# A change to a kernel

A Trainium2 kernel in raw Bass. Each change is traced through the code before it is run; then its result is given, and at the end why.

## The inputs

From the reference program:

~~~python
D_MODEL = 1024
BATCH = 1
SEQ = 512
DEPTH = 1
CHUNK = 64
Q_BLOCK = 128
ROPE_THETA = 500000.0
NORM_EPS = 1e-6
A_HEADS = 8
A_HEAD_DIM = 64
IDX_HEADS = 8
IDX_DIM = 64
TOPK_KEYS = 256
B_HEADS = 4
B_QK_DIM = 64
B_V_DIM = 2 * B_QK_DIM
ROT_DIM = A_HEAD_DIM // 4
N_EXPERTS = 32
TOP_EXPERTS = 4
D_EXPERT = 1024
SWIGLU_LIMIT = 7.0
SWIGLU_ALPHA = 1.702
MOE_BLOCK = 128
SPLITS = (A_HEADS * A_HEAD_DIM,
          A_HEAD_DIM,
          A_HEAD_DIM,
          IDX_HEADS * IDX_DIM,
          IDX_DIM,
          IDX_HEADS,
          B_HEADS * 2 * B_QK_DIM,
          B_HEADS * 2 * B_QK_DIM,
          B_HEADS * B_V_DIM)
D_IN = sum(SPLITS)
SPLIT_OFFSETS = np.cumsum(SPLITS)[:-1].tolist()
D_MIX = A_HEADS * A_HEAD_DIM + B_HEADS * B_V_DIM
kernel_name = 'hybrid_dsa_diffattn_moe_block'
_drawn_inputs = setup_inputs
def setup_inputs(seed: int = 0) -> dict:
    key = jax.random.key(seed)
    ks = jax.random.split(key, 24)
    f32 = jnp.float32
    L = DEPTH
    nrm = lambda k, shape, scale: jax.random.normal(k, shape, f32) * scale
    gain = lambda k, shape: 1.0 + 0.02 * jax.random.normal(k, shape, f32)
    x = jax.random.normal(ks[0], (BATCH, SEQ, D_MODEL), f32)
    offsets = jax.random.randint(ks[1], (BATCH, 1), 0, 4096) * CHUNK
    positions = (offsets + jnp.arange(SEQ)[None, :]).astype(jnp.int32)
    return {
        'x': x,
        'positions': positions,
        'g_attn': gain(ks[2], (L, D_MODEL)),
        'w_in': nrm(ks[3], (L, D_MODEL, D_IN), D_MODEL ** -0.5),
        'g_qa': gain(ks[4], (L, A_HEAD_DIM)),
        'g_ka': gain(ks[5], (L, A_HEAD_DIM)),
        'g_idx_k': gain(ks[6], (L, IDX_DIM)),
        'lambda_q1': nrm(ks[7], (L, B_QK_DIM), 0.1),
        'lambda_k1': nrm(ks[8], (L, B_QK_DIM), 0.1),
        'lambda_q2': nrm(ks[9], (L, B_QK_DIM), 0.1),
        'lambda_k2': nrm(ks[10], (L, B_QK_DIM), 0.1),
        'g_qb': gain(ks[11], (L, B_QK_DIM)),
        'g_kb': gain(ks[12], (L, B_QK_DIM)),
        'g_subln': gain(ks[13], (L, B_V_DIM)),
        'w_o': nrm(ks[14], (L, D_MIX, D_MODEL), D_MIX ** -0.5),
        'g_ffn': gain(ks[15], (L, D_MODEL)),
        'w_router': nrm(ks[16], (L, D_MODEL, N_EXPERTS), D_MODEL ** -0.5),
        'b_router': nrm(ks[17], (L, N_EXPERTS), 0.01),
        'w_gu': nrm(ks[18], (L, N_EXPERTS, D_MODEL, 2 * D_EXPERT), D_MODEL ** -0.5),
        'b_gu': nrm(ks[19], (L, N_EXPERTS, 2 * D_EXPERT), 0.02),
        'w_down': nrm(ks[20], (L, N_EXPERTS, D_EXPERT, D_MODEL), D_EXPERT ** -0.5),
        'b_down': nrm(ks[21], (L, N_EXPERTS, D_MODEL), 0.02),
    }
def setup_inputs(seed=0):
    import zlib
    import numpy as np
    out = dict(_drawn_inputs(seed))
    spreads = {}
    factors = {'g_qa': 4.275,
     'g_ka': 6.712,
     'lambda_k2': 12.84,
     'b_gu': 5.723,
     'b_down': 6.583,
     'b_router': 3.193,
     'g_kb': 2.79}
    for name, (base, spread) in spreads.items():
        noise = np.random.default_rng([zlib.crc32(name.encode()), seed]).standard_normal(out[name].shape)
        drawn = base * np.exp(spread * noise) if base else spread * noise
        out[name] = __import__('jax').numpy.asarray(drawn.astype(out[name].dtype))
    for name, factor in factors.items():
        out[name] = (out[name] * factor).astype(out[name].dtype)
    return out
~~~

## The kernel

This version passes the check below. Parts that the changes do not touch are left out, as marked.

~~~python
import math
from contextlib import ExitStack
import numpy as np
import concourse.bass as bass
from concourse import mybir
ALU = mybir.AluOpType
ACT = mybir.ActivationFunctionType
AX = mybir.AxisListType
F32 = mybir.dt.float32
F32R = mybir.dt.float32r
BF16 = mybir.dt.bfloat16
I32 = mybir.dt.int32
U32 = mybir.dt.uint32
P = 128
SEQ, D = 512, 1024
T = SEQ // P
KD = D // P
# ... lines 18 to 24 left out
E, TOPE, DE = 32, 4, 1024
# ... lines 26 to 50 left out
def make_plan():
# ... lines 52 to 63 left out
    def product_of(n):
        if not 0 <= n < len(units):
            return None
        t, j = units[n]
        if j < 8:
# ... lines 69 to 75 stand in the diff
        if n < len(units):
            t, j = units[n]
# ... lines 78 to 131 left out
def number(kinds, count=lambda st: 1):
    at, out = 0, {}
    for st in PLAN:
        if st[0] in kinds:
            out[st] = at
            at += count(st)
    out["all"] = at
    return out
def turns_in(st):
# ... lines 141 to 148 stand in the diff
HEADED = [u for u in range(len(ITEMS)) if has_heads(u)]
NORMED = [u for u in HEADED if CHUNKS[ITEMS[u][0]][0] != "iq"]
N_TOPK_SCORES = HI * (T - 1)
NG, ND = KD, KD // 2
# ... lines 153 to 158 stand in the diff
          lambda_q2, lambda_k2, g_qb, g_kb, g_subln, w_o, g_ffn, w_router, b_router,
          w_gu, b_gu, w_down, b_down, out):
    with ExitStack() as ctx:
        at = {"free": 16512}
        def place(name, shape, dt, offset=None):
            size = int(np.prod(shape[1:])) * mybir.dt.size(dt)
            size = -(-size // 32) * 32
            if offset is None:
                offset = at["free"]
                at["free"] += size
            return nc.alloc_sbuf_tensor_at(name, shape, dt, offset=offset).ap()
        def sem(name):
            return ctx.enter_context(nc.semaphore(name))
# ... lines 172 to 179 left out
        WR = place("WR", [P, 4, 1024], F32)
# ... lines 181 to 195 left out
        yB = y[:, 512:1024].rearrange("p (h d) -> p h d", h=HB)
        xres = WR[:, 1, :]
# ... lines 198 to 204 stand in the diff
        wraw = [place(f"wraw{s}", [P, 2048], F32, offset=base + 8192 * s if s < 6 else o_qb + 66560 + 8192 * (s - 6))
                for s in range(RAW)]
        bgs = place("bgs", [2 * E, 3072], F32R, offset=o_qb)
        bg_raw = place("bg_raw", [2 * E, 3072], F32, offset=o_qb + 12288)
        aT = place("aT", [P, 2, KD, P], F32R, offset=o_qb + 16384)
        xT = place("xT", [P, 2, KD, P], F32R, offset=o_qb + 24576)
        acts = place("acts", [P, 3, 1024], F32, offset=o_qb + 32768)
        xg1 = place("xg1", [P, D], F32, offset=o_qb + 45056)
        ysb = place("ysb", [P, D], F32, offset=o_qb + 50176)
        xg0 = place("xg0", [P, D], F32, offset=o_qb + 54272)
# ... lines 215 to 222 stand in the diff
        one = place("one", [P, T, TOPE, E], F32, offset=o_qb + 58368)
        onek = place("onek", [P, T, TOPE, E], F32, offset=o_qb + 60416)
        gden = place("gden", [P, T, E], F32, offset=o_qb + 62464)
        kef = place("kef", [P, T, E], F32, offset=o_qb + 62976)
        ident = place("ident", [P, P], F32)
# ... lines 228 to 233 stand in the diff
        posf = place("posf", [P, T], F32)
        ang = place("ang", [P, T, HALF], F32)
# ... lines 236 to 241 stand in the diff
        ss = place("ss", [P, 5, 8], F32)
        rstd = place("rstd", [P, 5, 8], F32)
# ... lines 244 to 250 left out
        rl = place("rl", [P, 16], F32)
        tss = place("tss", [P, 4], F32)
# ... lines 253 to 258 stand in the diff
        gate = place("gate", [P, T, TOPE], F32)
        gsum = place("gsum", [P, T], F32)
        iota = place("iota", [P, P], F32)
# ... lines 262 to 272 left out
        cmax = place("cmax", [P, 1], F32)
        cnt = place("cnt", [P, 1], I32)
        pick = place("pick", [2 * E, E + 1], F32)
        assert at["free"] <= nc.sbuf_usable_end, at["free"]
        ps = ctx.enter_context(nc.psum_tensor("ps", [P, 8, 512], F32))
        S_BANK, TP_BANK, ACC, OB, OA = 0, 2, 4, 6, 7
        GU, DN, TP = 0, 4, 6
# ... lines 280 to 285 stand in the diff
        gf_in = sem("gf_in")
        const = sem("const")
        pool_step = sem("pool_step")
        dve_step = sem("dve_step")
# ... lines 290 to 325 left out
        x1_ok = sem("x1_ok")
        x1_sq = sem("x1_sq")
# ... lines 328 to 333 stand in the diff
        gates_in = sem("gates_in")
        gates_exp = sem("gates_exp")
# ... lines 336 to 341 stand in the diff
        landed = [sem(f"landed{s}") for s in range(RAW)]
        chunk_hi = sem("chunk_hi")
        chunk_lo = sem("chunk_lo")
        chunk_used = sem("chunk_used")
        slots_ok = sem("slots_ok")
        pick_ok = sem("pick_ok")
        idx_ps = sem("idx_ps")
        idx_ok = sem("idx_ok")
        gates_ok = sem("gates_ok")
        gate_ps = sem("gate_ps")
        gslot_ok = sem("gslot_ok")
        ohd_ok = sem("ohd_ok")
        passed_ok = sem("passed_ok")
# ... lines 355 to 365 left out
        act_ok = sem("act_ok")
# ... lines 367 to 369 left out
        yrow_ok = sem("yrow_ok")
        scattered = sem("scattered")
        round_step = sem("round_step")
# ... lines 373 to 440 left out
        def tbank(g):
            return ps[:, TP_BANK + g % 2, :]
        def wait_bank(eng, g):
            if g >= 2:
                eng.wait_ge(turn_read[g % 2], g // 2)
        def wait_turns(eng, g):
            eng.wait_ge(turn_read[0], (g + 1) // 2)
            eng.wait_ge(turn_read[1], g // 2)
        def through(st):
            return TURN[st] + turns_in(st)
# ... lines 451 to 465 left out
        def is0(r):
            return isinstance(r, int) and r == 0
        def after(eng, s, value):
            if not (isinstance(value, int) and value <= 0):
                eng.wait_ge(s, value)
# ... lines 471 to 480 left out
        def done(r, e, c):
            return PER_ROUND * r + chunk_no(e, c) + 1
        def chunk_src(e, c):
            if c < NG:
# ... lines 485 to 493 stand in the diff
            after(eng, chunk_lo, PER_ROUND * r + n - RAW + 1)
            eng.dma_start(w if c < NG else w.rearrange("p (j n) -> p j n", j=2), chunk_src(e, c)) \
               .then_inc(landed[n % RAW], 16)
        def split_hi(act, r, e, c):
            n = chunk_no(e, c)
            act.wait_ge(landed[n % RAW], 16 * (PER_ROUND // RAW * r + n // RAW + 1))
            after(act, chunk_used, PER_ROUND * r + n - HL + 1)
            act.activation(whl[:, n % HL, 0, :], wraw[n % RAW], ACT.Copy).then_inc(chunk_hi, 1)
        def split_lo(eng, r, e, c):
            n = chunk_no(e, c)
            eng.wait_ge(chunk_hi, done(r, e, c))
# ... lines 505 to 510 stand in the diff
                    one_round(r)
                eng.nop()
        block = ctx.enter_context(nc.Block())
        @block.sync
        def _(sp):
            for t in range(T):
                sp.dma_start(xs[:, t, :], x[0, rows_of(t), :]).then_inc(x_in[t], 16)
            for m in range(4 * (WO + 2)):
                c, q = m // 4, m % 4
                if m >= 4:
                    sp.wait_ge(w_lo, m - 3)
# ... lines 522 to 528 left out
                if m == 3:
                    for dst, row in small:
                        sp.dma_start(dst, row, allow_slow_non_contiguous=True).then_inc(small_in, 16)
            sp.wait_ge(values_ok, HB + HA)
            sp.dma_start(GF, bc(g_ffn)).then_inc(gf_in, 16)
            sp.wait_ge(w_lo, 4 * (WO + 2))
            for t in range(T):
                if t >= 1:
                    sp.wait_ge(logit_ps, t)
                if t == T - 1:
                    sp.wait_ge(score_ps, SCORE["all"])
                    for h in range(2):
                        sp.dma_start(bg_raw[E * h:E * h + E, 0:2 * DE], b_gu[0]).then_inc(bg_in, 16)
                        sp.dma_start(bg_raw[E * h:E * h + E, 2 * DE:3 * DE], b_down[0]).then_inc(bg_in, 16)
                sp.dma_start(xres, x[0, rows_of(t), :]).then_inc(xres_in, 16)
# ... lines 544 to 546 left out
                sp.wait_ge(x1_ok, t + 1)
                sp.dma_start(out[0, rows_of(t), :], x1).then_inc(rows_out, 16)
                sp.wait_ge(h2_ok, t + 1)
                sp.dma_start(hd[rows_of(t), :], h2).then_inc(rows_out, 16)
            for c in range(6, NG):
                load_chunk(sp, 0, 0, c)
            def stream(r):
                for e, c in chunks():
                    if not is0(r) or chunk_no(e, c) >= RAW:
# ... lines 556 to 561 stand in the diff
            def link(ins):
                steps[0] += 1
                ins.then_inc(pool_step, 1)
                pool.wait_ge(pool_step, steps[0])
# ... lines 566 to 591 left out
            for st in PLAN:
# ... lines 593 to 596 left out
                elif st[0] == "norm" and st[1] in NORMED:
# ... lines 598 to 600 left out
                    pool.tensor_tensor(view, view, gain_of(u), ALU.mult).then_inc(gained, 1)
# ... lines 602 to 618 left out
                elif st[0] == "post_mean":
                    pool.wait_ge(x1_mean, st[1] + 1)
# ... lines 621 to 628 stand in the diff
            def gather(r, j):
                pool.wait_ge(idx_ok, E * r + j + 1)
                after(pool, xT_ps, 2 * E * r + 2 * max(j - 1, 0))
                if not is0(r):
                    pool.tensor_tensor(passed[:, j:j + 1], zero, zero, ALU.add).then_inc(passed_ok, 1)
                pool.indirect_dma_start(xg[j % 2], None, hd, bass.IndirectOffsetOnAxis(ap=idx[:, j:j + 1], axis=0),
                                        bounds_check=SEQ - 1, oob_is_err=False).then_inc(gathered[j % 2], 16)
            def scatter(r, e):
                pool.wait_ge(yrow_ok, E * r + e + 1)
                after(pool, scattered, 16 * (E * r + e))
                if not is0(r):
                    pool.tensor_tensor(passed[:, E + e:E + e + 1], zero, zero, ALU.add).then_inc(passed_ok, 1)
                pool.indirect_dma_start(out[0], bass.IndirectOffsetOnAxis(ap=idx[:, e:e + 1], axis=0),
                                        ysb, None, bounds_check=SEQ - 1, oob_is_err=False,
                                        compute_op=ALU.add).then_inc(scattered, 16)
            def pool_round(r):
                gather(r, 0)
                gather(r, 1)
                for i in range(E + 2):
                    if i >= 2:
# ... lines 649 to 662 stand in the diff
                   .then_inc(x_sum, 1)
            for st in PLAN:
# ... lines 665 to 759 left out
                elif kind == "mix_b":
# ... lines 761 to 765 left out
                    else:
                        st_y = ("turn_y", t - 1)
                        act.wait_ge(turned, through(st_y))
# ... lines 769 to 790 left out
                elif kind == "biases":
                    act.wait_ge(bg_ok, 1)
                    act.activation(bgs, bg_raw, ACT.Copy).then_inc(bg_hi, 1)
                elif kind == "post_norm" and st[1] == T - 1:
                    act.wait_ge(acc_ps, T)
                    split_hi(act, 0, 0, 0)
                elif kind == "post":
# ... lines 798 to 826 stand in the diff
                act.activation(sel_gu, pick[:, e:e + 1].to_broadcast([2 * E, P]), ACT.Copy).then_inc(pick_ok, 1)
            def pick_dn(r, e):
                after(act, down_bias_mm, E * r + e)
                act.activation(sel_dn, pick[:, e:e + 1].to_broadcast([2 * E, P]), ACT.Copy).then_inc(sel_ok, 1)
            def turn_x_hi(r, j):
                after(act, chunk_used, PER_ROUND * r if j == 0 else done(r, j - 1, NG - 1))
                for b in range(2):
                    act.wait_ge(xT_ps, 2 * E * r + 2 * j + b + 1)
                    act.activation(xT[:, 0, 4 * b:4 * b + 4, :],
# ... lines 836 to 845 stand in the diff
                act.wait_ge(chunk_used, done(r, e, NG - 1))
                after(act, act_ok, E * r + e)
                act.activation(acts[:, 0, :].rearrange("p (a n) -> p a n", a=2), ps[:, GU:GU + 2, :], ACT.Sigmoid,
                               scale=ALPHA).then_inc(sig_ok, 1)
            def y_rows(r, e):
# ... lines 851 to 861 stand in the diff
                    split_hi(act, 0, 0, 2)
                    split_hi(act, 0, 0, 3)
                turn_x_hi(r, 0)
                for c in range(HL if is0(r) else 0, NG):
                    split_hi(act, r, 0, c)
                    if c == 5:
# ... lines 868 to 877 stand in the diff
                        if c == 4:
                            turn_a_hi(r, i - 1)
# ... lines 880 to 886 left out
                    for c in range(NG, NCH - 1):
                        split_hi(act, r, i - 1, c)
                    sigmoid(r, i)
# ... lines 890 to 900 stand in the diff
        @block.vector
        def _(dve):
            steps = [0]
            def link(ins):
                steps[0] += 1
                ins.then_inc(dve_step, 1)
                dve.wait_ge(dve_step, steps[0])
            dve.wait_ge(x_sum, T)
            dve.tensor_scalar(ss[:, 4, 0:T], ss[:, 3, 0:T], 1.0 / D, EPS, ALU.mult, ALU.add).then_inc(x_mean, 1)
            for st in PLAN:
                kind = st[0]
                if kind == "turn_h":
                    k, g = st[1], TURN[st]
                    dve.wait_ge(hi_ok, SPLIT[st] + 1)
                    dve.scalar_tensor_tensor(out=HT[:, 1, k, :], in0=tbank(g), scalar=gcol[:, k:k + 1],
                                             in1=HT[:, 0, k, :].bitcast(F32), op0=ALU.mult,
                                             op1=ALU.subtract).then_inc(turn_read[g % 2], 1)
# ... lines 918 to 921 left out
                elif kind == "sums":
# ... lines 923 to 929 left out
                    if u in NORMED:
# ... lines 931 to 938 left out
                        dve.tensor_scalar(ss[:, k % 4, 0:n], ss[:, k % 4, 0:n], 1.0 / HD, EPS, ALU.mult,
                                          ALU.add).then_inc(summed, 1)
# ... lines 941 to 1024 left out
                elif kind == "mix_b":
# ... lines 1026 to 1028 left out
                    dve.tensor_scalar(ss[:, 4, 0:HB], ss[:, 4, 0:HB], 1.0 / (2 * HD), EPS, ALU.mult,
                                      ALU.add).then_inc(yss, 1)
# ... lines 1031 to 1046 left out
                elif kind == "setup":
# ... lines 1048 to 1060 left out
                    dve.tensor_scalar(cyc, cyc, -1.0, math.pi / 2, ALU.mult, ALU.add).then_inc(angles, 1)
                    link(dve.tensor_tensor(lamv[:, 0:2, :], lamv[:, 0:2, :], lamv[:, 2:4, :], ALU.mult))
                    dve.tensor_reduce(lams[:, 2:4], lamv[:, 0:2, :], AX.X, ALU.add).then_inc(lam_in, 1)
# ... lines 1064 to 1066 left out
                    link(dve.tensor_tensor(lams[:, 4:5], lams[:, 1:2], lams[:, 0:1], ALU.subtract))
                    link(dve.tensor_scalar(lams[:, 4:5], lams[:, 4:5], -LAM_INIT, None, ALU.add))
# ... lines 1069 to 1074 stand in the diff
                       .then_inc(bg_ok, 1)
                    dve.wait_ge(bg_hi, 1)
                    dve.tensor_tensor(bgs[E:2 * E, :], bg_raw[E:2 * E, :], bgs[E:2 * E, :].bitcast(F32),
                                      ALU.subtract).then_inc(bg_ok, 1)
                elif kind == "post":
# ... lines 1080 to 1084 left out
                    dve.tensor_tensor(x1.rearrange("p (a n) -> p a n", a=2), ps[:, ACC:ACC + 2, :],
                                      xres.rearrange("p (a n) -> p a n", a=2), ALU.add).then_inc(x1_ok, 1)
# ... lines 1087 to 1091 left out
                elif kind == "post_norm":
                    t = st[1]
                    dve.wait_ge(x1_root, t + 1)
                    if t == 0:
# ... lines 1096 to 1137 stand in the diff
                                       .to_broadcast([P, T * TOPE, E]), ALU.mult))
                link(dve.tensor_reduce(gden, onek.rearrange("p t k e -> p t e k"), AX.X, ALU.add))
                for n in range(3):
                    ins = dve.tensor_copy(tokg[:, :, 0:E, n], gden)
                    if n == 2:
                        ins.then_inc(gates_ok, 1)
# ... lines 1144 to 1149 stand in the diff
                   .then_inc(idx_ok, 1)
            def slot_gates(r, j):
                dve.wait_ge(gate_ps, E * r + j + 1)
                dve.tensor_reduce(gslot[:, j:j + 1], gates_ps(j), AX.X, ALU.add) \
                   .then_inc(gslot_ok, 1)
            def turn_x_lo(r, j):
                for b in range(2):
                    dve.wait_ge(xT_hi, 2 * E * r + 2 * j + b + 1)
                    dve.tensor_tensor(xT[:, 1, 4 * b:4 * b + 4, :],
                                      ps[:, TP + b, :].rearrange("p (k n) -> p k n", k=4),
                                      xT[:, 0, 4 * b:4 * b + 4, :].bitcast(F32), ALU.subtract) \
                       .then_inc(xT_lo, 1)
# ... lines 1162 to 1170 stand in the diff
                dve.tensor_scalar(acts[:, 1, :].rearrange("p (a n) -> p a n", a=2), ps[:, GU + 2:GU + 4, :],
                                  LIMIT + 1.0, 1.0 - LIMIT, ALU.min, ALU.max).then_inc(lin_ok, 1)
            def activate(r, e):
                dve.wait_ge(sig_ok, E * r + e + 1)
                dve.wait_ge(lin_ok, E * r + e + 1)
                dve.scalar_tensor_tensor(out=acts[:, 1, :], in0=acts[:, 0, :], scalar=SIG_TOP, in1=acts[:, 1, :],
                                         op0=ALU.min, op1=ALU.mult).then_inc(prod_ok, 1)
                dve.wait_ge(prod_ok, E * r + e + 1)
                after(dve, aT_ps, 2 * E * r + 2 * e)
                dve.scalar_tensor_tensor(out=acts[:, 2, :].rearrange("p (a n) -> p a n", a=2),
                                         in0=ps[:, GU:GU + 2, :], scalar=LIMIT,
                                         in1=acts[:, 1, :].rearrange("p (a n) -> p a n", a=2),
                                         op0=ALU.min, op1=ALU.mult).then_inc(act_ok, 1)
            def dve_round(r):
                if not is0(r):
# ... lines 1186 to 1210 stand in the diff
                    for c in range(NG, NCH - 1):
                        split_lo(dve, r, i - 1, c)
# ... lines 1213 to 1215 left out
                    lin(r, i)
                    if i + 1 < E:
# ... lines 1218 to 1226 stand in the diff
        def _(pe):
            def three(dst, a, b, k_first, k_last):
# ... lines 1229 to 1231 left out
            def turn(g, sources):
                wait_bank(pe, g)
                for j, s_ in enumerate(sources):
                    ins = pe.transpose(tbank(g)[:, j * P:(j + 1) * P], s_, ident)
                ins.then_inc(turned, 1)
# ... lines 1237 to 1239 left out
            for st in PLAN:
# ... lines 1241 to 1243 left out
                elif kind == "proj":
                    u = st[1]
                    c, t = ITEMS[u]
                    if u == 0:
                        wait_turns(pe, KD)
# ... lines 1249 to 1262 left out
                elif kind == "iscore":
                    _, t, h = st
                    v, w = SCORE[st], keys_of(t)
                    if v == 0:
                        wait_turns(pe, through(("turn_heads", ITEM_NO[(1, T - 1)])))
# ... lines 1268 to 1322 left out
                elif kind == "out_proj":
                    _, t, k = st
                    if k == 0:
                        wait_turns(pe, through(("turn_y", t)))
                        pe.wait_ge(w_lo, 4 * (WO + 2))
                        if t >= 1:
                            pe.wait_ge(logit_ok, t)
                    for h in range(2):
                        ins = three(ps[:, ACC + h, :], [yT[:, a, k, :] for a in range(2)],
# ... lines 1332 to 1350 stand in the diff
                    pe.matmul(dst, ones, selb[:, b, :], start=(b == 0), stop=False)
                pe.matmul(dst, tri, selb[:, t, :], start=(t == 0), stop=True)
# ... lines 1353 to 1356 left out
            def find(r, j):
                pe.wait_ge(slots_ok, E * r + j + 1)
# ... lines 1359 to 1364 left out
            def find_gates(r, j):
                if is0(r) and j == 0:
                    pe.wait_ge(gates_ok, 1)
                for t in range(T):
                    ins = pe.matmul(gates_ps(j), oh[:, j % 2, t, :], tokg[:, t, j, :],
# ... lines 1370 to 1376 stand in the diff
                    for k in range(4):
                        ins = pe.transpose(ps[:, TP + b, k * P:(k + 1) * P],
                                           xg[j % 2][:, (4 * b + k) * P:(4 * b + k + 1) * P], ident)
                    ins.then_inc(xT_ps, 1)
            def turn_a(r, e):
                pe.wait_ge(act_ok, E * r + e + 1)
                for b in range(2):
                    for k in range(4):
                        ins = pe.transpose(ps[:, TP + b, k * P:(k + 1) * P],
                                           acts[:, 2, (4 * b + k) * P:(4 * b + k + 1) * P], ident)
                    ins.then_inc(aT_ps, 1)
            def chunk_products(r, e, c, a, banks):
                pe.wait_ge(chunk_lo, done(r, e, c))
                nj = len(a[0])
                w = whl[:, chunk_no(e, c) % HL].rearrange("p s (j n) -> p s j n", j=nj)
                last = c in (NG - 1, NCH - 1)
                for j in range(nj):
                    for n, (x_, b) in enumerate(((0, 0), (0, 1), (1, 0))):
                        for q, bank in enumerate(banks):
# ... lines 1396 to 1408 stand in the diff
                    if c == 0 and i:
                        turn_a(r, i - 1)
                    if c == 5 and i + 2 < E:
                        after(pe, aT_lo, 2 * E * r + 2 * i)
# ... lines 1413 to 1421 stand in the diff
                ins.then_inc(down_bias_mm, 1)
# ... lines 1423 to 1442 stand in the diff
                    gate_up(r, i)
# ... lines 1444 to 1450 stand in the diff
_INS = ['x', 'positions', 'g_attn', 'w_in', 'g_qa', 'g_ka', 'g_idx_k', 'lambda_q1', 'lambda_k1',
        'lambda_q2', 'lambda_k2', 'g_qb', 'g_kb', 'g_subln', 'w_o', 'g_ffn', 'w_router', 'b_router',
# ... lines 1453 to 1469 left out
~~~

## The check

Each version is built for the chip and then run in the instruction-level simulator with its race detector on. The run must end, and the outputs must be finite and agree with the reference within bounds. A version can fail by a data race, a semaphore race, a deadlock, NaN or inf, wrong values, a read of memory that it has not written, or a refusal by the build. The simulator fills memory that was never written with NaN and refuses most reads of bytes that still belong to an earlier tile.

## Change 1, to the kernel above

~~~diff
--- before.py
+++ after.py
@@ -69,7 +69,7 @@
             return ("B", t, j // 2) if j % 2 else None
         return ("A", t, j - 8)
     late = {-5: ["mix_b"], -3: ["mix_norm"], 3: ["mix_a"], 4: ["turn_y"], 13: ["post"],
-            14: ["post_mean"], 15: ["post_norm"], 16: ["turn_h2"], 17: ["route"]}
+            14: ["turn_x1", "post_mean"], 15: ["post_norm"], 16: ["route"]}
     def attend(n):
         if n == len(units) + 5:
             plan.append(("biases",))
@@ -141,8 +141,8 @@
     if st[0] == "turn_heads":
         name = CHUNKS[ITEMS[st[1]][0]][0]
         return {"iq": 2, "aq": 2, "bq": 2, "kvi": 1, "bk": 4}[name]
-    return {"turn_h": 1, "turn_p": 1, "turn_y": 2, "turn_h2": 2}[st[0]]
-TURN = number(("turn_h", "turn_heads", "turn_p", "turn_y", "turn_h2"), turns_in)
+    return {"turn_h": 1, "turn_p": 1, "turn_y": 2, "turn_x1": 2}[st[0]]
+TURN = number(("turn_h", "turn_heads", "turn_p", "turn_y", "turn_x1"), turns_in)
 SPLIT = number(("turn_h", "turn_y"), turns_in)
 SCORE = number(("iscore", "score"))
 PROD = number(("turn_p",))
@@ -153,6 +153,7 @@
 NCH = NG + ND
 PER_ROUND = NCH * E
 RAW, HL = 8, 4
+LEAD = 3
 SIG_TOP = 1.0 / (1.0 + math.exp(-ALPHA * LIMIT))
 ROUNDS = SEQ // P
 def build(nc, x, positions, g_attn, w_in, g_qa, g_ka, g_idx_k, lambda_q1, lambda_k1,
@@ -198,7 +199,7 @@
         h2 = WR[:, 2, :]
         x1 = WR[:, 3, :]
         yT = stk
-        h2T = xres.rearrange("p (k n) -> p k n", k=KD)
+        x1T = xres.rearrange("p (k n) -> p k n", k=KD)
         GF = rel.rearrange("p a b -> p (a b)")
         whl = place("whl", [P, HL, 2, 2048], F32R, offset=base + 49152)
         o_qb = base + 49152 + 65536
@@ -215,8 +216,6 @@
         xg = [xg0, xg1]
         oh = place("oh", [P, 2, T, P], BF16, offset=o_qb + 82944)
         rank = place("rank", [P, T, E + 1], F32, offset=o_qb + 63488)
-        selm = place("selm", [P, T, E], F32, offset=o_qb + 64032)
-        selb = place("selb", [P, T, E], BF16, offset=o_qb + 64544)
         sel_gu = place("sel_gu", [2 * E, P], F32R, offset=o_qb + 64800)
         sel_dn = place("sel_dn", [2 * E, P], F32R, offset=o_qb + 65312)
         at["free"] = kept
@@ -228,6 +227,7 @@
         identb = place("identb", [P, P], BF16)
         causal = place("causal", [P, P], BF16)
         gcol = place("gcol", [P, KD], F32)
+        gfcol = place("gfcol", [P, KD], F32)
         gh = place("gh", [P, 5, HD], F32)
         gsub = place("gsub", [P, 2 * HD], F32)
         posi = place("posi", [P, T], I32)
@@ -236,6 +236,8 @@
         cyc = place("cyc", [P, T, HALF], F32)
         cosr = place("cosr", [P, T, ROT], F32)
         sinr = place("sinr", [P, T, ROT], F32)
+        selm = place("selm", [P, T, E], F32, offset=at["free"])
+        one_t = place("one_t", [P, TOPE, E], F32, offset=at["free"] + 512)
         lamv = place("lamv", [P, 4, HD], F32)
         lams = place("lams", [P, 8], F32)
         half = place("half", [P, 16], F32)
@@ -253,6 +255,7 @@
         wrt = place("wrt", [P, KD, E], F32)
         brt = place("brt", [P, E], F32)
         lg = place("lg", [P, T, E], F32)
+        selb = place("selb", [P, T, E], BF16)
         top8 = place("top8", [P, T, 8], F32)
         idx8 = place("idx8", [P, T, 8], U32)
         idxf = place("idxf", [P, T, TOPE], F32)
@@ -280,6 +283,7 @@
         hd = nc.dram_tensor("h_rows", (SEQ, D), F32).ap()
         x_in = [sem(f"x_in{t}") for t in range(T)]
         gcol_in = sem("gcol_in")
+        gfcol_in = sem("gfcol_in")
         small_in = sem("small_in")
         piece_in = [sem(f"piece_in{s}") for s in range(4)]
         xres_in = sem("xres_in")
@@ -328,6 +332,7 @@
         x1_mean = sem("x1_mean")
         x1_root = sem("x1_root")
         h2_ok = sem("h2_ok")
+        wrt_ok = sem("wrt_ok")
         logit_ps = sem("logit_ps")
         logit_ok = sem("logit_ok")
         rows_out = sem("rows_out")
@@ -336,6 +341,7 @@
         picked = sem("picked")
         rank_ps = sem("rank_ps")
         routed = sem("routed")
+        counted = sem("counted")
         bg_in = sem("bg_in")
         bg_hi = sem("bg_hi")
         bg_ok = sem("bg_ok")
@@ -485,9 +491,13 @@
                 return w_gu[0, e, c * P:(c + 1) * P, :]
             return w_down[0, e].rearrange("(q j p) n -> q p j n", q=ND, j=2)[c - NG]
         def slot_ps(j):
-            return ps[:, GU if j == 1 else TP + 1, 0:1]
+            return ps[:, DN + j if j < 2 else TP + 1, 0:1]
         def gates_ps(j):
-            return ps[:, GU + 1 if j == 1 else TP, 0:3]
+            return ps[:, DN + j if j < 2 else TP, 0:3]
+        def a_of(e):
+            return xT if e == E - 1 else aT
+        def dn_bank(e):
+            return GU if e == E - 1 else DN
         def load_chunk(eng, r, e, c):
             n = chunk_no(e, c)
             w = wraw[n % RAW]
@@ -505,6 +515,7 @@
             eng.tensor_tensor(whl[:, n % HL, 1, :], wraw[n % RAW], whl[:, n % HL, 0, :].bitcast(F32),
                               ALU.subtract).then_inc(chunk_lo, 1)
         def more_rounds(eng, one_round):
+            eng.wait_ge(counted, 1)
             most = eng.value_load(cnt[0:1, 0:1], min_val=0, max_val=SEQ)
             with eng.Fori(1, ROUNDS) as r:
                 with eng.If(most > r * P):
@@ -556,6 +567,7 @@
                         load_chunk(sp, r, e, c)
             stream(0)
             more_rounds(sp, stream)
+            sp.wait_ge(scattered, 16 * E)
         @block.gpsimd
         def _(pool):
             steps = [0]
@@ -621,8 +633,6 @@
                     pool.tensor_tensor(tss[:, 2:3], tss[:, 1:2], half[:, 0:1], ALU.pow).then_inc(x1_root, 1)
             pool.wait_ge(logit_ok, T)
             pool.memset(xg[0], 0.0).then_inc(xg_clear, 1)
-            pool.wait_ge(chunk_lo, 1)
-            split_lo(pool, 0, 0, 1)
             pool.wait_ge(rows_out, 32 * T)
             pool.memset(xg[1], 0.0).then_inc(xg_clear, 1)
             pool.wait_ge(xg_clear, 2)
@@ -649,14 +659,17 @@
                         scatter(r, i - 2)
                     if i + 2 < E:
                         gather(r, i + 2)
-                after(pool, passed_ok, 2 * E * r)
-                pool.wait_ge(scattered, 16 * (E * r + E))
+                if not is0(r):
+                    pool.wait_ge(passed_ok, 2 * E * r)
+                    pool.wait_ge(scattered, 16 * (E * r + E))
             pool_round(0)
             more_rounds(pool, pool_round)
         @block.scalar
         def _(act):
             act.dma_start(gcol, g_attn[0].rearrange("(k p) -> p k", p=P), allow_slow_non_contiguous=True) \
                .then_inc(gcol_in, 16)
+            act.dma_start(gfcol, g_ffn[0].rearrange("(k p) -> p k", p=P), allow_slow_non_contiguous=True) \
+               .then_inc(gfcol_in, 16)
             for t in range(T):
                 act.wait_ge(x_in[t], 16)
                 act.activation(squares[:, t, :], xs[:, t, :], ACT.Square, accum_out=ss[:, 3, t:t + 1]) \
@@ -798,29 +811,25 @@
                     t = st[1]
                     act.wait_ge(x1_ok, t + 1)
                     act.activation(h2, x1, ACT.Square, accum_out=tss[:, 0:1]).then_inc(x1_sq, 1)
-                elif kind == "turn_h2":
+                elif kind == "turn_x1":
                     g = TURN[st]
                     if g % 2 == 0:
                         j = 0
                     else:
                         j = 1
                     act.wait_ge(turned, g + j + 1)
-                    act.activation(h2T[:, 4 * j:4 * j + 4, :], tbank(g + j)
+                    act.activation(x1T[:, 4 * j:4 * j + 4, :], tbank(g + j)
                                    .rearrange("p (k n) -> p k n", k=4), ACT.Copy).then_inc(turn_read[0], 1)
             split_hi(act, 0, 0, 1)
             act.wait_ge(gates_in, 1)
             act.activation(gate, gate, ACT.Exp).then_inc(gates_exp, 1)
             def slots(r, j):
-                if is0(r) and j == 0:
-                    act.wait_ge(routed, 1)
-                elif j == 0:
-                    act.wait_ge(round_step, r)
-                after(act, gate_ps, E * r + j - 1 if j or not is0(r) else 0)
+                after(act, gate_ps, E * r + j - 1)
                 after(act, slots_ok, E * r + j)
                 for t in range(T):
                     ins = act.activation(ohd[:, t, :], iota, ACT.Abs, bias=rank[:, t, j:j + 1], scale=-1.0)
                 ins.then_inc(ohd_ok, 1)
-                act.wait_ge(ohd_ok, E * r + j + 1)
+                act.wait_ge(ohd_ok, (E - 2) * r + j - 1)
                 act.activation(oh[:, j % 2], ohd, ACT.Relu, bias=1.0, scale=-1.0).then_inc(slots_ok, 1)
             def pick_gu(r, e):
                 after(act, bias_mm, E * r + e)
@@ -836,10 +845,13 @@
                                    ps[:, TP + b, :].rearrange("p (k n) -> p k n", k=4), ACT.Copy) \
                        .then_inc(xT_hi, 1)
             def turn_a_hi(r, e):
-                after(act, chunk_used, PER_ROUND * r if e == 0 else done(r, e - 1, NCH - 1))
+                if e == E - 1:
+                    act.wait_ge(chunk_used, done(r, e, NG - 1))
+                else:
+                    after(act, chunk_used, PER_ROUND * r if e == 0 else done(r, e - 1, NCH - 1))
                 for b in range(2):
                     act.wait_ge(aT_ps, 2 * E * r + 2 * e + b + 1)
-                    act.activation(aT[:, 0, 4 * b:4 * b + 4, :],
+                    act.activation(a_of(e)[:, 0, 4 * b:4 * b + 4, :],
                                    ps[:, TP + b, :].rearrange("p (k n) -> p k n", k=4), ACT.Copy) \
                        .then_inc(aT_hi, 1)
             def sigmoid(r, e):
@@ -851,11 +863,9 @@
                 act.wait_ge(chunk_used, done(r, e, NCH - 1))
                 act.wait_ge(gslot_ok, E * r + e + 1)
                 after(act, scattered, 16 * (E * r + e))
-                act.activation(ysb.rearrange("p (a n) -> p a n", a=2), ps[:, DN:DN + 2, :], ACT.Copy,
+                act.activation(ysb.rearrange("p (a n) -> p a n", a=2), ps[:, dn_bank(e):dn_bank(e) + 2, :], ACT.Copy,
                                scale=gslot[:, e:e + 1]).then_inc(yrow_ok, 1)
             def act_round(r):
-                slots(r, 0)
-                slots(r, 1)
                 pick_gu(r, 0)
                 pick_dn(r, 0)
                 if is0(r):
@@ -868,10 +878,12 @@
                         slots(r, 2)
                     if c == 6:
                         pick_gu(r, 1)
+                for c in range(LEAD):
+                    split_hi(act, r, 1, c)
                 sigmoid(r, 0)
                 turn_x_hi(r, 1)
                 for i in range(1, E):
-                    for c in range(NG):
+                    for c in range(LEAD if i == 1 else 0, NG):
                         split_hi(act, r, i, c)
                         if c == 3 and i >= 2:
                             y_rows(r, i - 2)
@@ -890,11 +902,13 @@
                     if i + 1 < E:
                         turn_x_hi(r, i + 1)
                     split_hi(act, r, i - 1, NCH - 1)
-                for c in range(NG, NCH):
-                    split_hi(act, r, E - 1, c)
+                pick_dn(r, E - 1)
+                split_hi(act, r, E - 1, NG)
+                split_hi(act, r, E - 1, NG + 1)
+                turn_a_hi(r, E - 1)
+                split_hi(act, r, E - 1, NG + 2)
                 y_rows(r, E - 2)
-                pick_dn(r, E - 1)
-                turn_a_hi(r, E - 1)
+                split_hi(act, r, E - 1, NG + 3)
                 y_rows(r, E - 1)
             act_round(0)
             more_rounds(act, act_round)
@@ -1069,6 +1083,9 @@
                     dve.wait_ge(sines, 2)
                     dve.tensor_scalar(sinr[:, :, 0:HALF], sinr[:, :, HALF:ROT], -1.0, None, ALU.mult)
                     link(dve.tensor_copy(cosr[:, :, HALF:ROT], cosr[:, :, 0:HALF]))
+                    dve.wait_ge(gfcol_in, 16)
+                    dve.tensor_tensor(wrt, wrt, gfcol.unsqueeze(2).to_broadcast([P, KD, E]), ALU.mult) \
+                       .then_inc(wrt_ok, 1)
                 elif kind == "biases":
                     dve.wait_ge(bg_in, 64)
                     dve.tensor_scalar(bg_raw[:, DE:2 * DE], bg_raw[:, DE:2 * DE], 1.0, None, ALU.add) \
@@ -1096,42 +1113,46 @@
                         dve.wait_ge(gf_in, 16)
                     dve.scalar_tensor_tensor(out=h2, in0=x1, scalar=tss[:, 2:3], in1=GF, op0=ALU.mult,
                                              op1=ALU.mult).then_inc(h2_ok, 1)
-                elif kind == "turn_h2":
+                elif kind == "turn_x1":
                     g = TURN[st]
                     j = 1 if g % 2 == 0 else 0
                     dve.wait_ge(turned, g + j + 1)
-                    dve.tensor_copy(h2T[:, 4 * j:4 * j + 4, :], tbank(g + j)
+                    dve.tensor_copy(x1T[:, 4 * j:4 * j + 4, :], tbank(g + j)
                                     .rearrange("p (k n) -> p k n", k=4)).then_inc(turn_read[1], 1)
                 elif kind == "route":
                     t = st[1]
                     if t == T - 1:
                         split_lo(dve, 0, 0, 0)
                     dve.wait_ge(logit_ps, t + 1)
-                    dve.tensor_tensor(lg[:, t, :], ps[:, ACC, 0:E], brt, ALU.add).then_inc(logit_ok, 1)
+                    dve.scalar_tensor_tensor(out=lg[:, t, :], in0=ps[:, ACC, 0:E], scalar=tss[:, 2:3], in1=brt,
+                                             op0=ALU.mult, op1=ALU.add).then_inc(logit_ok, 1)
                     dve.wait_ge(logit_ok, t + 1)
                     link(dve.max(top8[:, t, :], lg[:, t, :]))
                     link(dve.max_index(idx8[:, t, :], top8[:, t, :], lg[:, t, :]))
+                    link(dve.tensor_copy(idxf[:, t, :], idx8[:, t, 0:TOPE]))
+                    link(dve.tensor_tensor(one_t, iota[:, 0:E].unsqueeze(1).to_broadcast([P, TOPE, E]),
+                                           idxf[:, t, :].unsqueeze(2).to_broadcast([P, TOPE, E]), ALU.is_equal))
+                    link(dve.tensor_reduce(selm[:, t, :], one_t.rearrange("p k e -> p e k"), AX.X, ALU.add))
+                    dve.tensor_copy(selb[:, t, :], selm[:, t, :]).then_inc(picked, 1)
+            link(dve.memset(rank, -1.0))
             dve.tensor_tensor(gate, top8[:, :, 0:TOPE], top8[:, :, 0:1].to_broadcast([P, T, TOPE]),
                               ALU.subtract).then_inc(gates_in, 1)
-            link(dve.tensor_copy(idxf, idx8[:, :, 0:TOPE]))
-            link(dve.tensor_tensor(one.rearrange("p t k e -> p (t k) e"),
-                                   iota[:, 0:E].unsqueeze(1).to_broadcast([P, T * TOPE, E]),
-                                   idxf.rearrange("p t k -> p (t k)").unsqueeze(2)
-                                   .to_broadcast([P, T * TOPE, E]), ALU.is_equal))
-            link(dve.tensor_reduce(selm, one.rearrange("p t k e -> p t e k"), AX.X, ALU.add))
-            dve.tensor_copy(selb, selm).then_inc(picked, 1)
             dve.wait_ge(rank_ps, 1)
-            link(dve.memset(rank, -1.0))
             link(dve.scalar_tensor_tensor(out=kef, in0=ps[:, TP + 1, 0:T * E].rearrange("p (t e) -> p t e", t=T),
                                           scalar=1.0, in1=selm, op0=ALU.add, op1=ALU.mult))
-            link(dve.tensor_scalar(rank[:, :, 0:E], kef, -1.0, None, ALU.add))
-            link(dve.tensor_reduce(cmax, ps[:, TP + 1, T * E:(T + 1) * E], AX.X, ALU.max))
-            dve.tensor_copy(cnt, cmax).then_inc(routed, 1)
+            dve.tensor_scalar(rank[:, :, 0:E], kef, -1.0, None, ALU.add).then_inc(routed, 1)
+            def most_rows():
+                link(dve.tensor_reduce(cmax, ps[:, TP + 1, T * E:(T + 1) * E], AX.X, ALU.max))
+                dve.tensor_copy(cnt, cmax).then_inc(counted, 1)
             def spread_gates():
                 dve.wait_ge(gates_exp, 1)
                 link(dve.tensor_reduce(gsum, gate, AX.X, ALU.add))
                 link(dve.reciprocal(gsum, gsum))
                 link(dve.tensor_tensor(gate, gate, gsum.unsqueeze(2).to_broadcast([P, T, TOPE]), ALU.mult))
+                link(dve.tensor_tensor(one.rearrange("p t k e -> p (t k) e"),
+                                       iota[:, 0:E].unsqueeze(1).to_broadcast([P, T * TOPE, E]),
+                                       idxf.rearrange("p t k -> p (t k)").unsqueeze(2)
+                                       .to_broadcast([P, T * TOPE, E]), ALU.is_equal))
                 link(dve.tensor_tensor(onek.rearrange("p t k e -> p (t k) e"),
                                        one.rearrange("p t k e -> p (t k) e"),
                                        gate.rearrange("p t k -> p (t k)").unsqueeze(2)
@@ -1144,6 +1165,14 @@
                     else:
                         link(ins)
                         link(dve.tensor_tensor(gden, gden, tokg[:, :, 0:E, n], ALU.subtract))
+            def first_slots(r, j):
+                if j == 0 and is0(r):
+                    dve.wait_ge(routed, 1)
+                elif j == 0:
+                    dve.wait_ge(round_step, r)
+                for t in range(T):
+                    ins = dve.tensor_scalar(oh[:, j, t, :], iota, rank[:, t, j:j + 1], None, ALU.is_equal)
+                ins.then_inc(slots_ok, 1)
             def slot_rows(r, j):
                 dve.wait_ge(idx_ps, E * r + j + 1)
                 dve.tensor_scalar(idx[:, j:j + 1], slot_ps(j), float(FAR), None, ALU.add) \
@@ -1162,9 +1191,9 @@
             def turn_a_lo(r, e):
                 for b in range(2):
                     dve.wait_ge(aT_hi, 2 * E * r + 2 * e + b + 1)
-                    dve.tensor_tensor(aT[:, 1, 4 * b:4 * b + 4, :],
+                    dve.tensor_tensor(a_of(e)[:, 1, 4 * b:4 * b + 4, :],
                                       ps[:, TP + b, :].rearrange("p (k n) -> p k n", k=4),
-                                      aT[:, 0, 4 * b:4 * b + 4, :].bitcast(F32), ALU.subtract) \
+                                      a_of(e)[:, 0, 4 * b:4 * b + 4, :].bitcast(F32), ALU.subtract) \
                        .then_inc(aT_lo, 1)
             def lin(r, e):
                 dve.wait_ge(chunk_used, done(r, e, NG - 1))
@@ -1186,25 +1215,28 @@
                     dve.wait_ge(gate_ps, E * r)
                     dve.wait_ge(scattered, 16 * E * r)
                     dve.tensor_scalar(iota, iota, float(P), None, ALU.add).then_inc(round_step, 1)
+                first_slots(r, 0)
+                first_slots(r, 1)
                 slot_rows(r, 0)
                 slot_rows(r, 1)
                 if is0(r):
+                    most_rows()
                     spread_gates()
+                    split_lo(dve, 0, 0, 1)
+                turn_x_lo(r, 0)
                 slot_gates(r, 0)
                 slot_gates(r, 1)
-                if is0(r):
-                    dve.wait_ge(chunk_lo, 2)
-                    split_lo(dve, 0, 0, 2)
-                turn_x_lo(r, 0)
-                for c in range(3 if is0(r) else 0, NG):
+                for c in range(2 if is0(r) else 0, NG):
                     split_lo(dve, r, 0, c)
                 slot_rows(r, 2)
                 slot_gates(r, 2)
+                for c in range(LEAD):
+                    split_lo(dve, r, 1, c)
                 lin(r, 0)
+                activate(r, 0)
                 turn_x_lo(r, 1)
-                activate(r, 0)
                 for i in range(1, E):
-                    for c in range(NG):
+                    for c in range(LEAD if i == 1 else 0, NG):
                         split_lo(dve, r, i, c)
                         if c == 4:
                             turn_a_lo(r, i - 1)
@@ -1218,9 +1250,11 @@
                         turn_x_lo(r, i + 1)
                     activate(r, i)
                     split_lo(dve, r, i - 1, NCH - 1)
-                for c in range(NG, NCH):
-                    split_lo(dve, r, E - 1, c)
+                split_lo(dve, r, E - 1, NG)
+                split_lo(dve, r, E - 1, NG + 1)
                 turn_a_lo(r, E - 1)
+                split_lo(dve, r, E - 1, NG + 2)
+                split_lo(dve, r, E - 1, NG + 3)
             dve_round(0)
             more_rounds(dve, dve_round)
         @block.tensor
@@ -1332,19 +1366,20 @@
                                     [wbuf(WO + h)[:, b, k, :] for b in range(2)], k == 0, k == KD - 1)
                     if k == KD - 1:
                         ins.then_inc(acc_ps, 1)
-                elif kind == "turn_h2":
+                elif kind == "turn_x1":
                     t = st[1]
-                    pe.wait_ge(h2_ok, t + 1)
+                    pe.wait_ge(x1_ok, t + 1)
                     for j in range(2):
-                        turn(TURN[st] + j, [h2[:, (4 * j + k) * P:(4 * j + k + 1) * P] for k in range(4)])
+                        turn(TURN[st] + j, [x1[:, (4 * j + k) * P:(4 * j + k + 1) * P] for k in range(4)])
                 elif kind == "route":
                     t = st[1]
-                    wait_turns(pe, through(("turn_h2", t)))
+                    wait_turns(pe, through(("turn_x1", t)))
+                    pe.wait_ge(wrt_ok, 1)
                     for k in range(KD):
-                        ins = pe.matmul(ps[:, ACC, 0:E], h2T[:, k, :], wrt[:, k, :], start=(k == 0),
+                        ins = pe.matmul(ps[:, ACC, 0:E], x1T[:, k, :], wrt[:, k, :], start=(k == 0),
                                         stop=(k == KD - 1))
                     ins.then_inc(logit_ps, 1)
-            pe.wait_ge(picked, 1)
+            pe.wait_ge(picked, T)
             for t in range(T):
                 dst = ps[:, TP + 1, t * E:(t + 1) * E]
                 for b in range(t):
@@ -1370,7 +1405,8 @@
                                     start=(t == 0), stop=(t == T - 1))
                 ins.then_inc(gate_ps, 1)
             def turn_x(r, j):
-                pe.wait_ge(gslot_ok, E * r + min(j + 2, E))
+                if j:
+                    pe.wait_ge(gslot_ok, E * r + min(j + 2, E))
                 after(pe, aT_lo, 2 * E * r + 2 * max(j - 1, 0))
                 pe.wait_ge(gathered[j % 2], 16 * (E // 2 * r + j // 2 + 1))
                 for b in range(2):
@@ -1396,13 +1432,17 @@
                             ins = pe.matmul(bank, a[x_][j], w[:, b, j, 512 * q:512 * q + 512],
                                             start=False, stop=last and j == nj - 1 and n == 2)
                 ins.then_inc(chunk_used, 1)
-            def gate_up(r, i):
+            def gate_up_bias(r, i):
                 banks = [ps[:, GU + q, :] for q in range(4)]
                 pe.wait_ge(pick_ok, E * r + i + 1)
                 after(pe, act_ok, E * r + i)
                 for q, bank in enumerate(banks):
                     ins = pe.matmul(bank, sel_gu, bgs[:, 512 * q:512 * q + 512], start=True, stop=False)
                 ins.then_inc(bias_mm, 1)
+            def gate_up(r, i):
+                banks = [ps[:, GU + q, :] for q in range(4)]
+                if i:
+                    gate_up_bias(r, i)
                 pe.wait_ge(xT_lo, 2 * E * r + 2 * i + 2)
                 for c in range(NG):
                     chunk_products(r, i, c, [[xT[:, a, c, :]] for a in range(2)], banks)
@@ -1413,9 +1453,12 @@
                         find(r, i + 2)
                         find_gates(r, i + 2)
             def down(r, e):
-                banks = [ps[:, DN + q, :] for q in range(2)]
+                banks = [ps[:, dn_bank(e) + q, :] for q in range(2)]
                 pe.wait_ge(sel_ok, E * r + e + 1)
-                after(pe, yrow_ok, E * r + e)
+                if e == E - 1:
+                    pe.wait_ge(act_ok, E * r + E)
+                else:
+                    after(pe, yrow_ok, E * r + e)
                 for q, bank in enumerate(banks):
                     ins = pe.matmul(bank, sel_dn, bgs[:, 2 * DE + 512 * q:2 * DE + 512 * q + 512],
                                     start=True, stop=False)
@@ -1423,20 +1466,26 @@
                 pe.wait_ge(aT_lo, 2 * E * r + 2 * e + 2)
                 for c in range(NG, NCH):
                     k = 2 * (c - NG)
-                    chunk_products(r, e, c, [[aT[:, a, k + j, :] for j in range(2)] for a in range(2)], banks)
+                    chunk_products(r, e, c, [[a_of(e)[:, a, k + j, :] for j in range(2)] for a in range(2)], banks)
+                    if e == E - 2 and c == NG + 1:
+                        turn_a(r, E - 1)
             def pe_round(r):
                 if is0(r):
                     pe.wait_ge(routed, 1)
                 else:
                     pe.wait_ge(aT_lo, 2 * E * r)
                     pe.wait_ge(act_ok, E * r)
+                    pe.wait_ge(yrow_ok, E * r)
                 find(r, 0)
                 find(r, 1)
-                find_gates(r, 0)
-                find_gates(r, 1)
                 if is0(r):
                     pe.wait_ge(bg_ok, 2)
+                gate_up_bias(r, 0)
+                pe.wait_ge(counted, 1)
                 turn_x(r, 0)
+                for j in range(2):
+                    pe.wait_ge(idx_ok, E * r + j + 1)
+                    find_gates(r, j)
                 gate_up(r, 0)
                 turn_x(r, 1)
                 for i in range(1, E):
@@ -1444,7 +1493,6 @@
                     if i + 1 < E:
                         turn_x(r, i + 1)
                     down(r, i - 1)
-                turn_a(r, E - 1)
                 down(r, E - 1)
             pe_round(0)
             more_rounds(pe, pe_round)
~~~

### Trace

1. Hunks in order.
 - Plan: `turn_h2` becomes `turn_x1` at offset 14, and `route` moves to 16. `TURN` is renumbered; `LEAD` is 3.
 - Buffers: `x1T` replaces `h2T` on `xres`. `selm` and `one_t` go at `lamv`'s offset. `selb` and `gfcol` get their own space. New semaphores are `gfcol_in`, `wrt_ok` and `counted`.
 - Helpers: `slot_ps`/`gates_ps` use DN+j for j<2. `a_of` and `dn_bank` give the last expert xT and the GU banks. `more_rounds` waits `counted`.
 - SP ends on `scattered`. Pool drops `split_lo` of chunk 1 and its round-0 tail waits. ACT loads gfcol, and `slots` serves only j>=2.
 - ACT and DVE get LEAD chunks and a new tail order. DVE scales `wrt`, routes per t, and adds `most_rows` and `first_slots`.
 - PE: `turn_x1`, `picked` T, `gate_up_bias` moved early, `find_gates` later, `turn_a(E-1)` inside `down(E-2)`.

2. Overlay arithmetic. `lamv` is 4*64*4 = 1024 B. `selm` is 4*32*4 = 512 B at 0, and `one_t` is 4*32*4 = 512 B at 512, so the pair covers lamv exactly. lamv is reduced in `setup` on DVE, and selm is first written in `route` on DVE, many completed links later. New space is 256 B for `selb` and 32 B for `gfcol`; the total cannot be formed from the printed lines.

3. Is x1T safe on xres? PE transposes after `x1_ok` t+1, whose producer is the DVE add that reads xres. ACT and DVE write x1T only after `turned`. The next xres load waits `logit_ps` t, which follows the matmuls reading x1T. x1 itself is rewritten after `acc_ps`, a later PE product than the transposes. For g even, ACT takes bank g and DVE g+1; for g odd, ACT takes g+1. Each still increments its own `turn_read`. Closed.

4. Is the logit value right? The sum is x1 * (g*w), then times `tss[:, 2:3]`, plus brt: the same algebra as h2 @ w. DVE waited `x1_root` t+1 in `post_norm` (15), before `route` (16). Pool rewrites tss for t+1 only after an x1 that follows out_proj, which waits `logit_ok`. `wrt` is scaled after `gfcol_in` 16, and PE waits `wrt_ok`. The load of `wrt` and setup's wait for it are in omitted lines.

5. Routing per t: each DVE read-after-write passes through `link` or, for `lg`, through the wait on `logit_ok`; `selb[:, t]` increments `picked`, and PE waits 4. rank is memset under link. Then kef = (prefix+1)*selm, linked, and rank = kef-1 increments `routed`. Unselected rows give -1, which matches no iota; selected rows give the same one-hot as Relu(1-|d|). `one` is rebuilt in `spread_gates` from idxf and an iota not yet advanced, before `onek` reads it.

6. Slots and counts. DVE increments `slots_ok` to 1 and 2 in round 0. ACT at j=2 waits `slots_ok` 2 and `gate_ps` 1, increments `ohd_ok` to 1 and waits (E-2)*0+2-1 = 1. At j=31 it waits 30, the 30th increment. Round 1, j=2 waits 30+1 = 31. In round r DVE waits `gate_ps` E*r before touching iota and oh, so all ACT reads and increments precede. Could two incrementers meet one wait? ACT's third comes only after both DVE ones, so no.

7. PSUM in round 0. `find(0)` and `find(1)` write banks 4 and 5, where the logits and x1 sums were read before `routed`. `gate_up_bias` writes 0-3; route's `wait_turns` drained banks 2 and 3. Bank 7 still holds counts: `pe.wait_ge(counted, 1)` stands before `turn_x(0)`, after kef and cmax have both read it. `find_gates(j)` overwrites bank 4+j after `idx_ok` j+1, which is the DVE read's increment. Could `down(0)` overwrite gates unread? `turn_x(1)` waits `gslot_ok` 3 first. The Trainium skill's PSUM page names bank × quadrant as the unit to guard, and these waits guard whole banks.

8. Start-up cycle check. DVE does slots, `slot_rows` 0 and 1 (need find only), `most_rows`, then `spread_gates` (needs `gates_exp`, which ACT issues after `gates_in`). `split_lo` 1 needs `chunk_hi` 2, given before `gates_in`. `turn_x_lo(0)` needs ACT's turn, which needs PE `turn_x(0)`: counted, pick_ok, bg_ok, gathered 16. Pool gathers from `idx_ok` 1. Only then does `slot_gates(0)` need `gate_ps` 1, which PE issues after `turn_x(0)` in that same order. No cycle.
 ACT no longer waits `routed` before sel_gu and splits 2, 3; `gates_in` already follows all four logit reads.

9. LEAD. Chunks 8, 9, 10 in `split_hi` wait `chunk_used` 5, 6, 7, all from `gate_up(0)`. DVE splits the same three before `lin(0)`; `activate(0)` needs sigmoid, which ACT issues before `turn_x_hi(1)`. PE's `turn_x(1)` precedes its wait on `act_ok` 1, and activate does not need xT(1). The i=1 loops restart at c=3, with visible actions at c>=3. Some inner conditions are omitted.

10. Last expert, e=31. `gate_up(31)` finishes. ACT splits three down chunks of 30, then sigmoid(31); DVE splits them, then lin and activate, then the fourth. PE in `down(30)` at c=9 waits `act_ok` 32: activate needs only gate_up(31) and `aT_ps` 62, already issued at c==0. Banks 6 and 7 are free because `down(30)` waited `aT_lo` 62.
 ACT's split(31,8) waits for down chunk 8 of 30 and split(31,9) for chunk 9, both before turn_a. `turn_a_hi` waits `done(r,31,7)`, hence xT is no longer read. Split(31,10) needs chunk 10, and split(31,11) chunk 11. PE reaches these without needing expert 31's splits. No cycle.

11. `down(31)` writes banks 0 and 1 after `act_ok` 32; activate follows sigmoid and lin through their semaphores. `y_rows(31)` reads dn_bank after `chunk_used` done. Next round, PE waits `yrow_ok` E*r before find or bias, protecting both GU and DN. xT's next write waits `chunk_used` 12*E*r.

12. Removed Pool tail waits in round 0: does round 1 overwrite idx under a scatter? DVE waits `scattered` 16*E*r before new slots. Without later rounds, SP's `sp.wait_ge(scattered, 16 * E)` holds the end. Scatters are chained one by one, so no mixed increment meets it. Every engine's `value_load` now follows `counted` >= 1, and cnt is written once.

13. Weighing: no fault is met in the printed lines. The riskiest new access is `turn_x(0)` into bank 7, where the counts are still to be read; `pe.wait_ge(counted, 1)` closes it. What remains is the omitted wrt load, inner-loop conditions and the space total. The forecast is that this version passes.

Verdict before the run: it passes the check (chance of passing: 85 in 100).

### Result

The version passed the check. It also gave the right result on a Trainium2 chip.

## Why change 1 passed

A near version failed with a data race:

~~~text
PsumBankConflict: PSUM bank conflict (core 0): PE WRITE(ps) and the earlier DVE READ(ps) both use PSUM bank 7, partitions 0-31, and nothing orders them: the earlier instruction is DVE instruction #551 and engine PE is only synchronized with DVE instructions through #537.
Prior Instruction I-11068 : DVE TensorReduce out=[dt.float32@cmax_141_set:[[1, 128], [1, 1]]] in=[dt.float32@ps_set+3712:[[4096, 128], [1, 32]]] op=AluOpType.max axis=AxisListType.X  update:S[dve_step]++1
[cut]
~~~

From that version to this one:

~~~diff
--- before.py
+++ after.py
@@ -1221,7 +1221,7 @@
                 slot_rows(r, 1)
                 if is0(r):
+                    most_rows()
                     spread_gates()
                     split_lo(dve, 0, 0, 1)
-                    most_rows()
                 turn_x_lo(r, 0)
                 slot_gates(r, 0)
@@ -1482,4 +1482,5 @@
                     pe.wait_ge(bg_ok, 2)
                 gate_up_bias(r, 0)
+                pe.wait_ge(counted, 1)
                 turn_x(r, 0)
                 for j in range(2):
~~~

The weak place is PSUM bank 7. It holds the count columns that `most_rows` reads with `dve.tensor_reduce` into `cmax`, and `turn_x(r, 0)` later fills the same bank with transposes for b = 1. `routed` now fires at the rank write, before that reduction, and `turn_x` no longer waits for `gslot_ok` when j is 0. The remaining semaphores tell PE only that earlier DVE work is done. `pe.wait_ge(counted, 1)` closes the gap: `counted` is raised by the copy of `cmax` into `cnt`, which follows the linked reduction.

The near version lacked that wait and ran `most_rows` after `spread_gates`. Its message names the `TensorReduce` into `cmax` at `ps_set+3712`, and 7*512 + 128 = 3712, the count columns. PE was synchronized with DVE only through #537, while the read was #551. The PE write is likely the `turn_x(0)` transpose; the message names only the bank.

By the code, the new wait orders the two. Moving `most_rows` ahead of `spread_gates` orders nothing by itself; it shortens what PE waits for. The deciding rule is in the message, and the PSUM skill page agrees: two engines on one bank × quadrant need a semaphore between them.

The trace in hindsight. Step 7 decided it: it found the counts still unread in bank 7 and quoted the wait that closes it, and step 13 ranked that access riskiest. Recounting gives the same values: `ohd_ok` 1, 30 and 31, `chunk_used` 5, 6, 7, `act_ok` 32, `aT_ps` 62. The pass settles the doubts left over unprinted lines: the `wrt` load in step 4, the inner-loop conditions in step 9 and the space total in step 2. Steps 9 and 10 also leaned on the chunk numbering, whose definition is left out.

To carry over. When a change makes a producer signal earlier and drops a consumer's later wait, list every remaining read of the PSUM bank that the consumer overwrites, and find the semaphore raised after the last of them.
